# A change to a kernel

A Trainium2 kernel in Tile for eight cores. Each change is traced through the code before it is run; then its result is given, and at the end why.

## The inputs

From the reference program:

~~~python
D_MODEL = 2048
BATCH = 1
SEQ = 256
DEPTH = 1
CHUNK = 64
Q_BLOCK = 128
MEM_LEN = 256
EPS = 1e-6
CONV_WIDTH = 1024
SHORT_CONV_K = 3
DIFF_HEADS = 8
DIFF_QK_DIM = 64
DIFF_V_DIM = 2 * DIFF_QK_DIM
DIFF_QK_WIDTH = DIFF_HEADS * 2 * DIFF_QK_DIM
DIFF_WIDTH = DIFF_HEADS * DIFF_V_DIM
CROSS_HEADS = 4
CROSS_HEAD_DIM = 256
CROSS_WIDTH = CROSS_HEADS * CROSS_HEAD_DIM
N_BRANCH = 3
D_FF = 5632
FFN_CONV_K = 3
IN_SPLITS = (CONV_WIDTH, CONV_WIDTH, CONV_WIDTH, DIFF_QK_WIDTH, DIFF_QK_WIDTH, DIFF_WIDTH, CROSS_WIDTH)
IN_WIDTH = sum(IN_SPLITS)
IN_OFFSETS = tuple(int(o) for o in np.cumsum(IN_SPLITS)[:-1])
kernel_name = "hybrid_gated_conv_diffattn_memxattn_block"
_drawn_inputs = setup_float32
def setup_float32(seed: int = 0) -> dict:
    key = jax.random.key(0)
    ks = jax.random.split(key, 26)
    def nrm(k, shape, scale):
        return jax.random.normal(k, shape, jnp.float32) * scale
    def gain(k, shape):
        return 1.0 + 0.05 * jax.random.normal(k, shape, jnp.float32)
    L, D = DEPTH, D_MODEL
    return {
        "x": nrm(ks[0], (BATCH, SEQ, D), 1.0),
        "mem": nrm(ks[1], (BATCH, MEM_LEN, D), 1.0),
        "g_mix_pre": gain(ks[2], (L, D)),
        "w_in": nrm(ks[3], (L, D, IN_WIDTH), D ** -0.5),
        "w_gate": nrm(ks[4], (L, D, N_BRANCH * D), D ** -0.5),
        "b_gate": nrm(ks[5], (L, N_BRANCH * D), 0.02),
        "conv_w": nrm(ks[6], (L, SHORT_CONV_K, CONV_WIDTH), SHORT_CONV_K ** -0.5),
        "w_conv_out": nrm(ks[7], (L, CONV_WIDTH, D), CONV_WIDTH ** -0.5),
        "lambda_q1": nrm(ks[8], (L, DIFF_QK_DIM), 0.1),
        "lambda_k1": nrm(ks[9], (L, DIFF_QK_DIM), 0.1),
        "lambda_q2": nrm(ks[10], (L, DIFF_QK_DIM), 0.1),
        "lambda_k2": nrm(ks[11], (L, DIFF_QK_DIM), 0.1),
        "g_diff_sub": gain(ks[12], (L, DIFF_V_DIM)),
        "w_diff_out": nrm(ks[13], (L, DIFF_WIDTH, D), DIFF_WIDTH ** -0.5),
        "g_mem": gain(ks[14], (L, D)),
        "w_mem_kv": nrm(ks[15], (L, D, 2 * CROSS_WIDTH), D ** -0.5),
        "w_cross_out": nrm(ks[16], (L, CROSS_WIDTH, D), CROSS_WIDTH ** -0.5),
        "w_o": nrm(ks[17], (L, D, D), D ** -0.5),
        "g_mix_post": gain(ks[18], (L, D)),
        "g_ffn_pre": gain(ks[19], (L, D)),
        "w_up": nrm(ks[20], (L, D, 2 * D_FF), D ** -0.5),
        "ffn_conv_w": nrm(ks[21], (L, FFN_CONV_K, 2 * D_FF), FFN_CONV_K ** -0.5),
        "w_down": nrm(ks[22], (L, D_FF, D), D_FF ** -0.5),
        "g_ffn_post": gain(ks[23], (L, D)),
    }
def setup_float32(seed=0):
    import zlib
    import numpy as np
    out = dict(_drawn_inputs(seed))
    spreads = {}
    factors = {'b_gate': 8.0, 'lambda_k1': 8.0, 'lambda_q2': 8.0, 'g_mem': 8.0}
    for name, (base, spread) in spreads.items():
        noise = np.random.default_rng([zlib.crc32(name.encode()), seed]).standard_normal(out[name].shape)
        drawn = base * np.exp(spread * noise) if base else spread * noise
        out[name] = __import__('jax').numpy.asarray(drawn.astype(out[name].dtype))
    for name, factor in factors.items():
        out[name] = (out[name] * factor).astype(out[name].dtype)
    return out
def setup_inputs():
    return {k: jnp.asarray(v).astype(jnp.bfloat16) for k, v in setup_float32(0).items()}
~~~

## The kernel

This version passes the check below.

~~~python
from contextlib import ExitStack
from concourse import bass, mybir
from concourse.libnrt import PhysicalAddress, get_dma_mask_from_physical, logical_to_physical_core_id
from concourse.masks import make_identity
BF = mybir.dt.bfloat16
F32 = mybir.dt.float32
ACT = mybir.ActivationFunctionType
ALU = mybir.AluOpType
AX = mybir.AxisListType
GROUPS = [list(range(8))]
EPS = 1e-6
def input_shard_spec():
    ax = ("core_a", "core_b", "hbm")
    return {
        "x": (None, None, ax),
        "mem": (None, None, ax),
        "g_mem": (None, ax),
        "conv_w": (None, None, ax),
        "w_conv_out": (None, None, ax),
        "w_diff_out": (None, None, ax),
        "w_cross_out": (None, None, ax),
        "w_o": (None, None, ax),
        "w_down": (None, None, ax),
        "g_ffn_post": (None, ax),
        "g_mix_post": (None, ax),
    }
def kernel(tc, ins, outs):
    nc = tc.nc
    V, S, G, T, SY = nc.vector, nc.scalar, nc.gpsimd, nc.tensor, nc.sync
    es = ExitStack()
    es.enter_context(tc.manual_schedule(engines={mybir.EngineType.PE, mybir.EngineType.DVE, mybir.EngineType.Activation, mybir.EngineType.Pool}))
    P = es.enter_context(tc.tile_pool(name="persist", bufs=1))
    PS = es.enter_context(tc.tile_pool(name="ps", bufs=8, space=bass.MemoryType.PSUM))
    def psum(dtype=F32):
        n = 512 if dtype == F32 else 1024
        return PS.tile([128, n], dtype, tag="ps", name="ps")
    def tt(out, a, b, op, eng=None):
        return (eng or V).tensor_tensor(out=out, in0=a, in1=b, op=op)
    def ts(out, a, s1, s2, op0, op1=None):
        if op1 is None:
            return V.tensor_scalar(out=out, in0=a, scalar1=s1, scalar2=None, op0=op0)
        return V.tensor_scalar(out=out, in0=a, scalar1=s1, scalar2=s2, op0=op0, op1=op1)
    def stt(out, a, s, b, op0, op1):
        return V.scalar_tensor_tensor(out=out, in0=a, scalar=s, in1=b, op0=op0, op1=op1)
    def act(out, a, f, **kw):
        return S.activation(out=out, in_=a, func=f, **kw)
    pid = SY.partition_id()
    pair_col = pid * 128 + (pid % 2) * 896
    GX = P.tile([128, 40, 256], BF, name="GX")
    Gt = GX[:, 0:24, :].rearrange("p (b r) f -> p b r f", b=3)
    Mt = GX[:, 24:40, :].rearrange("p (r h) (j f) -> p r h j f", h=2, j=2)
    G01 = GX[:, 0:32, :].rearrange("p (g h r) (c f) -> p g h r c f", g=2, h=2, c=2)
    G2 = GX[:, 32:40, :].rearrange("p a b -> p (a b)").rearrange("p (h r f) -> p h r f", h=2, r=8)
    def ga(b, r, h):
        return G2[:, h, r, :] if b == 2 else G01[:, b // 3, h, r, b % 3, :]
    Zt = P.tile([128, 8, 2, 2, 128], BF, name="Zt")
    Sx = P.tile([128, 2, 256], F32, name="Sx")
    STG = P.tile([128, 2, 8, 1], F32, name="STG")
    STB = P.tile([128, 2, 8, 2], F32, name="STB")
    STX = P.tile([128, 2, 8, 2], F32, name="STX")
    msx = P.tile([128, 2], F32, name="msx")
    WO3 = P.tile([128, 24, 256], BF, name="wout")
    w_out = [WO3[:, i * 8:i * 8 + 8, :] for i in range(3)]
    X2 = WO3[:, 0:16, :].rearrange("p (r t) f -> p r t f", t=2)
    w_o = P.tile([128, 16, 256], BF, name="wo")
    Ft = w_o.rearrange("p (r t) f -> p r t f", t=2)
    SSx = P.tile([128, 2, 8, 2], F32, name="SSx")
    GH = P.tile([128, 4, 256], BF, name="GH")
    w_up = [P.tile([128, 8, 1408], BF, name="wup0"), None]
    xg2 = P.tile([128, 16, 256], BF, name="xg2")
    PT = P.tile([128, 128], F32, name="PT")
    PRa = P.tile([18, 128], BF, name="PRa")
    PRm = P.tile([16, 128], BF, name="PRm")
    PRb = P.tile([64, 128], BF, name="PRb")
    idb = P.tile([128, 128], BF, name="idb")
    idf = P.tile([128, 128], F32, name="idf")
    onesf = P.tile([128, 128], F32, name="onesf")
    onesb = P.tile([128, 128], BF, name="onesb")
    rbc = P.tile([128, 256], F32, name="rbc")
    rA = P.tile([128, 2, 128], BF, name="rA")
    r2 = P.tile([128, 2, 128], F32, name="r2")
    rT = P.tile([128, 2], F32, name="rT")
    half = P.tile([128, 8], F32, name="halfc")
    xoT = P.tile([128, 2, 256], BF, name="xoT")
    gpost = P.tile([128, 256], BF, name="gpost")
    gates = P.tile([128, 6, 256], BF, name="gates")
    mT = P.tile([128, 2, 2, 128], BF, name="mT")
    zb = P.tile([128, 2, 2, 128], BF, name="zb")
    qz = P.tile([128, 2, 256], BF, name="qz")
    kT = P.tile([128, 256], BF, name="kT")
    XV = P.tile([128, 256], BF, name="XV")
    xq = P.tile([128, 256], BF, name="xq")
    kc = P.tile([128, 256], BF, name="kc")
    XM = P.tile([128, 256], BF, name="XM")
    ccn = P.tile([128, 256], BF, name="ccn")
    cvn = P.tile([128, 256], BF, name="cvn")
    GW = P.tile([128, 48, 256], BF, name="GW")
    w_g = [GW[:, i * 16:i * 16 + 16, :] for i in range(3)]
    w_dn = GW[:, 0:40, :].rearrange("p (b c) n -> p b c n", b=5)
    w_dh = GW[:, 40:44, :]
    xg = P.tile([128, 16, 256], BF, name="xg")
    h2 = xg.rearrange("p a f -> p (a f)").rearrange("p (h k f) -> p h k f", h=2, k=16)
    ot = xg.rearrange("p a f -> p (a f)").rearrange("p (t d) -> p t d", t=2)
    ecm = tc.tile_pool(name="early", bufs=1)
    E = ecm.__enter__()
    xo = E.tile([128, 2, 256], BF, name="xo")
    memo = E.tile([128, 2, 256], BF, name="memo")
    lam4 = E.tile([1, 4, 64], BF, name="lam4")
    w_pr = [E.tile([128, 16, 256], BF, name=f"wpr{i}") for i in range(3)]
    w_cb = E.tile([128, 16, 128], BF, name="wcb")
    R = [E.tile([128, 2, 256], BF, name=f"rp{i}") for i in range(4)]
    w_pr.append(E.tile([128, 16, 256], BF, name="wpr3"))
    moT = E.tile([128, 2, 256], BF, name="moT")
    memT = GX[:, 24:40, :]
    inflight = []
    params = []
    win = [6.0]
    SYNC = mybir.DependencyInfo(mybir.DependencyClass.Sync, mybir.DependencyReason.DATA)
    def wload(out, in_, cost):
        ins_ = SY.dma_start(out=out, in_=in_)
        tot = cost
        for prev, c in reversed(inflight):
            if tot + c > win[0]:
                tc.add_manual_dep(ins_.ins, prev, SYNC, reason="bounded prefetch")
                break
            tot += c
        inflight.append((ins_.ins.name, cost))
        if params:
            params.pop(0)()
    def load_row(eng, dst, n):
        eng.dma_start(out=dst, in_=ins[n][0].rearrange("(a b) -> a b", b=128))
    def load_pair(i, part=range(4)):
        src_, off = ((ins["w_in"], 3072), (ins["w_in"], 5120), (ins["w_mem_kv"], 0), (ins["w_in"], 1024))[i]
        src = src_[0].rearrange("(k p) c -> p k c", p=128)[:, :, bass.ds(pair_col + off, 256)]
        for q in part:
            ks = slice(q * 4, q * 4 + 4) if i else slice(q % 2 * 8 + q // 2, q % 2 * 8 + 8, 2)
            wload(w_pr[i][:, ks], src[:, ks], 0.79)
    def load_cb():
        src = ins["w_in"][0].rearrange("(k p) c -> p k c", p=128)[:, :, bass.ds(pid * 128, 128)]
        for q in range(4):
            wload(w_cb[:, q * 4:q * 4 + 4], src[:, q * 4:q * 4 + 4], 0.73)
    def load_gate(i):
        src = ins["w_gate"][0].rearrange("(k p) c -> p k c", p=128)[:, :, bass.ds(pid * 256 + i * 2048, 256)]
        for q in range(4):
            wload(w_g[i][:, q * 4:q * 4 + 4], src[:, q * 4:q * 4 + 4], 0.79)
    R_MIX, R_MEM, R_FFN, R_BG, R_CW, R_SUB, R_GO, R_FG, R_FV, R_FH, R_GF = 0, 16, 32, 64, 70, 73, 74, 76, 91, 106, 109
    S.dma_start(out=xo[:], in_=ins["x"][0].rearrange("(t p) d -> p t d", p=128))
    load_row(S, PRa[0:16], "g_mix_pre")
    S.dma_start(out=PRa[16:18], in_=ins["g_mem"][0].rearrange("(a b) -> a b", b=128))
    make_identity(nc, idb[:])
    V.memset(PRb[:], 0.0)
    V.memset(onesf[:], 1.0)
    make_identity(nc, idf[:])
    G.memset(half[:], -0.5)
    V.memset(onesb[:], 1.0)
    V.memset(qz[64:128, 0, :], 0.0)
    V.memset(qz[0:64, 1, :], 0.0)
    B0 = 64
    fcw = ins["ffn_conv_w"][0].rearrange("t (h c) -> t h c", h=2)
    def prow(r, n, src):
        SY.dma_start(out=PRb[r - B0:r - B0 + n, :], in_=src)
    def fold(src):
        return src.rearrange("(a b) -> a b", b=128)
    load_pair(0, (0, 1, 2))
    win[0] = 3.3
    c1cm = tc.collective(replica_groups=GROUPS, sems=80, shared_outs=[X2, Ft, SSx[:], GH[:], STX[:], xg2[:], GX[:], Zt[:], Sx[:], STG[:], STB[:], qz[:], kT[:], XV[:], xq[:], kc[:], XM[:], ccn[:], cvn[:]])
    c1 = c1cm.__enter__()
    sent = {}
    def send(cc, sem, pieces, to=range(8)):
        n_eng = 16 // len(to)
        for arm in tc.SwitchCoreId([mybir.EngineType.Pool], n=256):
            me = arm.logical % 8
            base = arm.logical - me
            phys = [logical_to_physical_core_id(base + r, arm.node_id_4 & 1, trn_type="TRN2") for r in range(8)]
            taken, tr = 0, []
            reach = {d: get_dma_mask_from_physical(phys[me], phys[d]) for d in (me ^ t for t in to)}
            for d in sorted(reach, key=lambda d: bin(reach[d]).count("1")):
                free = reach[d] & ~taken
                mask = sum(1 << e for e in [e for e in range(16) if free >> e & 1][:n_eng])
                taken |= mask
                pa = PhysicalAddress.from_phys(phys[d])
                mine = [(src, bass.Dst(dst, rid=pa.rid, pnc=pa.pnc, write_sem=cc.sems[sem].sem)) for src, dst in pieces(me, d)]
                if len(mine) == 1:
                    tr.append(bass.RemoteDMATransfer(dma_engine_mask=mask, srcs=[mine[0][0]], dsts=[mine[0][1]], alu_op=0))
                else:
                    tr.append(bass.RemoteDMATransfer(dma_engine_mask=mask, pieces=[([bass.Src(s_)], [d_]) for s_, d_ in mine], alu_op=0))
            local = cc.sems[len(cc.sems) // 2 + sem]
            cc.remote_dma_fused(tr, local_sem=local)
        sent[id(cc), sem] = [src for d in range(2) for src, _ in pieces(d, d ^ to[0])]
        return 16
    def finish(cc, sems):
        for sem in sems:
            cc.wait_inc(cc.sems[len(cc.sems) // 2 + sem], 16, acquire_for_writing=sent[id(cc), sem], block_collective=True)
    def allgather(cc, dst, src, sem, acq):
        inc = send(cc, sem, lambda me, d: [(src, dst(me))])
        cc.wait_inc(cc.sems[sem], inc, acquire=[acq])
    def col(r):
        return PT[:, r:r + 1]
    own = E.tile([128, 2, 2], F32, name="own")
    def own_stats(i, src, dve):
        for t in range(2):
            junk = E.tile([128, 256], BF, tag=f"junk{i}", name="junk")
            if dve:
                V.scalar_tensor_tensor(out=junk[:], in0=src[:, t], scalar=1.0, in1=src[:, t], op0=ALU.mult, op1=ALU.mult, accum_out=own[:, i, t:t + 1])
            else:
                act(junk[:], src[:, t], ACT.Square, accum_out=own[:, i, t:t + 1])
    def own_T(src):
        p = psum(BF)
        for j in range(2):
            for t in range(2):
                T.transpose(p[:, j * 256 + t * 128:j * 256 + t * 128 + 128], src[:, t, j * 128:(j + 1) * 128], idb[:])
        return p
    def norm_stat(rc, ms, i):
        sq = E.tile([128, 2], F32, tag="sq", bufs=2, name="sq")
        V.tensor_reduce(out=sq[:], in_=STX[:, i].rearrange("p r t -> p t r"), axis=AX.X, op=ALU.add)
        ts(ms, sq[:], 1.0 / 2048, EPS, ALU.mult, ALU.add)
        tt(rc, ms, half[:, 0:2], ALU.pow, eng=G)
    def bcast(dst, c, n):
        dg = E.tile([128, 2, 128], F32, tag="diag", name="diag")
        for t in range(2):
            ts(dg[:, t, :], idf[:], c[:, t:t + 1], None, ALU.mult)
        p = psum()
        for t in range(2):
            T.matmul(p[:, t * 128:(t + 1) * 128], lhsT=onesf[:], rhs=dg[:, t, :], start=True, stop=True)
        act(dst, p[:, 0:256], ACT.Copy)
    EO = [k for j in range(2) for k in range(j, 16, 2)]
    def proj(w, src, p, cols=slice(0, 128)):
        for k in range(16):
            T.matmul(p, lhsT=w[:, k, cols], rhs=src[:, k, :], start=(k == 0), stop=(k == 15))
    def spin(n):
        w = psum()
        for _ in range(n):
            T.matmul(w[:, 0:128], lhsT=idb[:], rhs=idb[:], start=True, stop=True)
    S.preload_act_table(ACT.Exp)
    spin(24)
    px = [psum(BF) for _ in range(2)]
    for j in range(2):
        for t in range(2):
            T.transpose(px[j][:, t * 128:t * 128 + 128], xo[:, t, j * 128:(j + 1) * 128], idb[:])
    own_stats(0, xo, False)
    V.tensor_copy(out=xoT[:, 0], in_=px[0][:, 0:256])
    inc = send(c1, 16, lambda me, d: [(xoT[:, 0], xg2[:, 2 * me])])
    c1.wait_inc(c1.sems[16], inc, acquire=[xg2[:, 0:16:2]])
    mark = V.tensor_copy(out=xoT[:, 1], in_=px[1][:, 0:256])
    inc = send(c1, 9, lambda me, d: [(xoT[:, 1, 0:128], xg2[:, 2 * me + 1, 0:128])])
    c1.wait_inc(c1.sems[9], inc, acquire=[xg2[:, 1:16:2, 0:128]])
    inc = send(c1, 39, lambda me, d: [(xoT[:, 1, 128:256], xg2[:, 2 * me + 1, 128:256]), (own[:, 0], STX[:, 0, me])])
    c1.wait_inc(c1.sems[39], inc, acquire=[xg2[:, 1:16:2, 128:256], STX[:, 0]])
    inflight.clear()
    inflight.append((mark.ins.name, 9.0))
    wload(memo[:], ins["mem"][0].rearrange("(t p) d -> p t d", p=128), 0.36)
    load_pair(0, (3,))
    load_row(SY, PRm[0:16], "g_ffn_pre")
    for i, n in enumerate(("lambda_q1", "lambda_k1", "lambda_q2", "lambda_k2")):
        G.dma_start(out=lam4[:, i, :], in_=ins[n][:, :])
    G.dma_start(out=PRb[R_SUB - B0:R_SUB - B0 + 1, :], in_=ins["g_diff_sub"][:, :])
    G.dma_start(out=PRb[R_CW - B0:R_CW - B0 + 3, :], in_=ins["conv_w"][0])
    G.dma_start(out=PRb[R_GO - B0:R_GO - B0 + 2, :], in_=fold(ins["g_mix_post"][0]))
    params += [lambda i=i: prow(R_BG + 2 * i, 2, fold(ins["b_gate"][0][bass.ds(pid * 256 + i * 2048, 256)])) for i in range(3)]
    params.append(lambda: prow(R_GF, 2, fold(ins["g_ffn_pre"][0][bass.ds(pid * 256, 256)])))
    for r, h in ((R_FG, 0), (R_FV, 1)):
        for t in range(3):
            params.append(lambda r=r, h=h, t=t: prow(r + 5 * t, 5, fold(fcw[t, h, bass.ds(pid * 704, 640)])))
    for h in range(2):
        params.append(lambda h=h: SY.dma_start(out=PRb[R_FH - B0:R_FH - B0 + 3, h * 64:h * 64 + 64], in_=fcw[:, h, bass.ds(pid * 704 + 640, 64)]))
    load_pair(1)
    load_pair(2)
    load_pair(3)
    load_cb()
    load_gate(1)
    load_gate(2)
    load_gate(0)
    for i, n in ((1, "w_diff_out"), (2, "w_cross_out"), (0, "w_conv_out")):
        src = ins[n][0].rearrange("(k p) c -> p k c", p=128)
        for q in range(2):
            wload(w_out[i][:, q * 4:q * 4 + 4], src[:, q * 4:q * 4 + 4], 0.79)
    wov = ins["w_o"][0].rearrange("(k p) c -> p k c", p=128)
    for q in range(4):
        wload(w_o[:, q * 4:q * 4 + 4], wov[:, q * 4:q * 4 + 4], 0.79)
    upv = ins["w_up"][0].rearrange("(k p) c -> p k c", p=128)
    def load_up_a():
        for k in range(0, 16, 2):
            for lo, off in ((0, 0), (768, 5632)):
                wload(w_up[k // 8][:, k % 8:k % 8 + 2, lo:lo + 384], upv[:, k:k + 2, bass.ds(pid * 704 + off, 384)], 0.59)
    def load_up_b():
        for k in range(0, 16, 2):
            for lo, n, off, c in ((384, 320, 384, 0.5), (1152, 256, 5632 + 384, 0.4)):
                wload(w_up[k // 8][:, k % 8:k % 8 + 2, lo:lo + n], upv[:, k:k + 2, bass.ds(pid * 704 + off, n)], c)
            if k % 4 == 2:
                wload(w_up[k // 8][:, k % 8 - 2:k % 8 + 2, 704:768], upv[:, k - 2:k + 2, bass.ds(pid * 704 + 5632 + 640, 64)], 0.37)
    ptp = psum(BF)
    T.transpose(ptp[:, 0:18], PRa[:], idb[0:18, 0:18])
    V.tensor_copy(out=PT[:, 0:18], in_=ptp[:, 0:18])
    spin(40)
    def scale_x(j, tok):
        for i, k in enumerate(range(j, 16, 2)):
            if i % 3 < 2:
                ts(xg[:, k, tok], xg2[:, k, tok], col(R_MIX + k), None, ALU.mult)
            else:
                act(xg[:, k, tok], xg2[:, k, tok], ACT.Copy, scale=col(R_MIX + k))
    scale_x(0, slice(0, 256))
    pp = psum()
    def pair0(ks, tok, cs=range(2)):
        for c in cs:
            for k in ks:
                T.matmul(pp[:, c * 256 + tok.start:c * 256 + tok.stop], lhsT=w_pr[0][:, k, c * 128:c * 128 + 128], rhs=xg[:, k, tok],
                         start=(k == 0 and c == 0), stop=(k == 15), skip_group_check=True)
    pair0(EO[:8], slice(0, 256), (0,))
    px = own_T(memo)
    pair0(EO[:8], slice(0, 256), (1,))
    own_stats(1, memo, False)
    scale_x(1, slice(0, 128))
    pair0(EO[8:], slice(0, 128))
    for j in range(2):
        ts(moT[:, j], px[:, j * 256:(j + 1) * 256], col(R_MEM + j), None, ALU.mult)
    norm_stat(rT[:], msx[:], 0)
    inc = send(c1, 15, lambda me, d: [(moT.rearrange("p a b -> p (a b)"), memT[:, 2 * me:2 * me + 2].rearrange("p a b -> p (a b)")), (own[:, 1], STX[:, 1, me])])
    c1.wait_inc(c1.sems[15], inc, acquire=[memT, STX[:, 1]])
    scale_x(1, slice(128, 256))
    pair0(EO[8:], slice(128, 256))
    rM = E.tile([128, 2], F32, name="rM")
    msm = E.tile([128, 2], F32, name="msm")
    rmb = E.tile([128, 256], F32, name="rmb")
    lp = E.tile([1, 2, 64], F32, name="lp")
    ls = E.tile([1, 2], F32, name="ls")
    le = E.tile([1, 4], F32, name="le")
    nlam = E.tile([128, 1], F32, name="nlam")
    vv = E.tile([128, 2, 128], BF, name="vv")
    pd = E.tile([128, 2, 2, 256], BF, name="pd")
    G.memset(pd[:], 0.0)
    def pair_mm(i, src):
        ps2 = psum()
        for c in range(2):
            proj(w_pr[i], src, ps2[:, c * 256:(c + 1) * 256], slice(c * 128, c * 128 + 128))
        return ps2
    def pair_send(i, ps2, rb, dsts, acq):
        tt(R[i][:], ps2[:].rearrange("p (c f) -> p c f", c=2), rb[:].unsqueeze(1).broadcast_to([128, 2, 256]), ALU.mult)
        inc = send(c1, 10 + i, lambda me, d: dsts(me % 2, R[i][:, d % 2]), to=[0, 1])
        c1.wait_inc(c1.sems[10 + i], inc, acquire=acq)
    bcast(rbc[:], rT, "r")
    ptp = psum(BF)
    T.transpose(ptp[:, 0:16], PRm[:], idb[0:16, 0:16])
    pair_send(0, pp, rbc, lambda kind, r: [(r[0:64], qz[0:64, 0]), (r[64:128], qz[64:128, 1])] if kind == 0 else [(r, kT[:])], [qz[:], kT[:]])
    V.tensor_copy(out=PT[:, 32:48], in_=ptp[:, 0:16])
    for i in range(2):
        tt(lp[:, i, :], lam4[:, 2 * i, :], lam4[:, 2 * i + 1, :], ALU.mult)
    V.tensor_reduce(out=ls[:], in_=lp[:], axis=AX.X, op=ALU.add)
    act(le[:, 0:2], ls[:], ACT.Exp)
    tt(le[:, 2:3], le[:, 1:2], le[:, 0:1], ALU.subtract)
    ts(le[:, 2:3], le[:, 2:3], -0.2, None, ALU.add)
    hb = P.tile([128, 6], F32, name="hb")
    ggo = P.tile([128, 2], F32, name="ggo")
    go5 = P.tile([128, 2], F32, name="go5")
    HS = [slice(0, 128), slice(128, 256)]
    gps = {}
    def gate_mm(b, h, p=None, js=range(2)):
        p = gps[b, h] = gps.get((b, h)) or (psum() if p is None else p)
        for j in js:
            for k in range(16):
                T.matmul(p[:, j * 128:(j + 1) * 128], lhsT=w_g[b][:, k, j * 128:(j + 1) * 128], rhs=xg[:, k, HS[h]],
                         start=(k == 0), stop=(k == 15))
    def gate_ev(b, h):
        gt = P.tile([128, 2, 128], F32, tag="gt", bufs=2, name="gth")
        tt(gt[:], gps[b, h][:, 0:256].rearrange("p (j f) -> p j f", j=2), rbc[:, HS[h]].unsqueeze(1).broadcast_to([128, 2, 128]), ALU.mult)
        for j in range(2):
            act(gates[:, b * 2 + j, HS[h]], gt[:, j], ACT.Tanh, scale=0.5, bias=hb[:, b * 2 + j:b * 2 + j + 1])
    def gate_half(b, h):
        gate_mm(b, h)
        gate_ev(b, h)
    pp = pair_mm(1, xg)
    pair_send(1, pp, rbc, lambda kind, r: [(r, XV[:] if kind == 0 else xq[:])], [XV[:], xq[:]])
    pl = psum()
    T.matmul(pl[:, 0:1], lhsT=onesf[0:1, :], rhs=le[:, 2:3], start=True, stop=True)
    V.tensor_copy(out=nlam[:], in_=pl[:, 0:1])
    norm_stat(rM[:], msm[:], 1)
    dgm = E.tile([128, 2, 128], F32, tag="diag", name="dgm")
    for t in range(2):
        ts(dgm[:, t, :], idf[:], rM[:, t:t + 1], None, ALU.mult)
    pscore = []
    for t2 in range(2):
        nk = 128 * (t2 + 1)
        p = psum()
        pv = p.rearrange("p (c k) -> p c k", c=2)
        for c2_ in range(2):
            T.matmul(pv[:, c2_, 0:nk], lhsT=qz[:, c2_, t2 * 128:(t2 + 1) * 128], rhs=kT[:, 0:nk], start=True, stop=True)
        pscore.append(pv)
    mx = E.tile([128, 2, 2], F32, name="mx")
    nb = E.tile([128, 2, 2], F32, name="nb")
    sm = E.tile([128, 2, 2], F32, name="sm")
    rs = E.tile([128, 2, 2], F32, name="rs")
    aa = E.tile([128, 2, 256], BF, name="aa")
    aT = E.tile([128, 2, 256], BF, name="aT")
    def soft(t):
        nk = 128 * (t + 1)
        pv = pscore[t]
        for hh in range(2):
            n = nk - 64 + 64 * hh
            hs = slice(hh * 64, hh * 64 + 64)
            V.tensor_reduce(out=mx[hs, t, :], in_=pv[hs, :, 0:n], axis=AX.X, op=ALU.max)
        ts(nb[:, t, :], mx[:, t, :], -0.125, None, ALU.mult)
        for hh in range(2):
            n = nk - 64 + 64 * hh
            hs = slice(hh * 64, hh * 64 + 64)
            for c in range(2):
                act(pd[hs, t, c, 0:n], pv[hs, c, 0:n], ACT.Exp, scale=0.125, bias=nb[hs, t, c:c + 1], accum_out=sm[hs, t, c:c + 1])
    def soft2(t):
        nk = 128 * (t + 1)
        V.reciprocal(out=rs[:, t, :], in_=sm[:, t, :])
        tt(rs[:, t, 1:2], rs[:, t, 1:2], nlam[:], ALU.mult)
        ta = P.tile([128, 256], F32, tag="gt", bufs=2, name="ta")
        ts(ta[:, 0:nk], pd[:, t, 1, 0:nk], rs[:, t, 1:2], None, ALU.mult)
        stt(aa[:, t, 0:nk], pd[:, t, 0, 0:nk], rs[:, t, 0:1], ta[:, 0:nk], ALU.mult, ALU.add)
    soft(0)
    pm = psum()
    proj(w_pr[2], memT, pm[:, 0:256], slice(0, 128))
    pq = psum()
    for t in range(2):
        T.matmul(pq[:, t * 128:(t + 1) * 128], lhsT=onesf[:], rhs=dgm[:, t, :], start=True, stop=True)
    act(rmb[:], pq[:, 0:256], ACT.Copy)
    proj(w_pr[2], memT, pm[:, 256:512], slice(128, 256))
    soft(1)
    pair_send(2, pm, rmb, lambda kind, r: [(r, kc[:] if kind == 0 else XM[:])], [kc[:], XM[:]])
    soft2(0)
    soft2(1)
    vc = E.tile([128, 2, 128], BF, name="vc")
    def token_major(dst, src):
        p = psum(BF)
        for t in range(2):
            T.transpose(p[:, t * 128:(t + 1) * 128], src[:, t * 128:(t + 1) * 128], idb[:])
        act(dst.rearrange("p a b -> p (a b)"), p[:, 0:256], ACT.Copy)
    so = E.tile([128, 2], F32, name="so")
    ro = E.tile([128, 2], F32, name="ro")
    jk = E.tile([128, 128], BF, name="jk")
    on = E.tile([128, 2, 128], BF, name="on")
    token_major(vv, XV)
    pp = psum()
    proj(w_pr[3], xg, pp[:, 0:256], slice(0, 128))
    def pair3b(ks):
        for k in ks:
            T.matmul(pp[:, 256:512], lhsT=w_pr[3][:, k, 128:256], rhs=xg[:, k, :], start=(k == 0), stop=(k == 15))
    pair3b(range(0, 8))
    p2 = psum(BF)
    T.transpose(p2[:, 0:128], aa[:, 0, 0:128], idb[:])
    for kb in range(2):
        T.transpose(p2[:, 128 + kb * 128:256 + kb * 128], aa[:, 1, kb * 128:(kb + 1) * 128], idb[:])
    V.tensor_copy(out=aT[:, 0, :], in_=p2[:, 0:256])
    V.tensor_copy(out=aT[:, 1, 128:256], in_=p2[:, 256:384])
    So = E.tile([128, 2, 256], F32, name="So")
    p = psum()
    for t2 in range(2):
        T.matmul(p[:, t2 * 256:(t2 + 1) * 256], lhsT=xq[:, t2 * 128:(t2 + 1) * 128], rhs=kc[:], start=True, stop=True)
    act(So.rearrange("p a b -> p (a b)"), p[:], ACT.Copy)
    inc = send(c1, 0, lambda me, d: [(So[:], Sx[:])], to=[1])
    c1.wait_inc(c1.sems[0], inc, acquire=[Sx[:]])
    pair3b(range(8, 16))
    pso = psum()
    for t in range(2):
        for kb in range(t + 1):
            T.matmul(pso[:, t * 128:(t + 1) * 128], lhsT=aT[:, kb, t * 128:(t + 1) * 128], rhs=vv[:, kb, :], start=(kb == 0), stop=(kb == t))
    for t in range(2):
        act(jk[:], pso[:, t * 128:(t + 1) * 128], ACT.Square, accum_out=so[:, t:t + 1])
    ts(so[:], so[:], 1.0 / 128, EPS, ALU.mult, ALU.add)
    tt(ro[:], so[:], half[:, 0:2], ALU.pow, eng=G)
    for t in range(2):
        ts(on[:, t, :], pso[:, t * 128:(t + 1) * 128], ro[:, t:t + 1], 0.8, ALU.mult, ALU.mult)
    pair_send(3, pp, rbc, lambda kind, r: [(r, ccn[:] if kind == 0 else cvn[:])], [ccn[:], cvn[:]])
    cbn = E.tile([128, 256], BF, name="cbn")
    pcb = psum()
    proj(w_cb, xg, pcb[:, 0:256])
    p = psum(BF)
    for t2 in range(2):
        T.transpose(p[:, t2 * 128:(t2 + 1) * 128], on[:, t2, :], idb[:])
    ptp = psum(BF)
    T.transpose(ptp[:, 0:64], PRb[:], idb[0:64, 0:64])
    V.tensor_copy(out=PT[:, 64:128], in_=ptp[:, 0:64])
    ts(hb[:], PT[:, R_BG:R_BG + 6], 0.5, None, ALU.mult)
    ts(go5[:], PT[:, R_GO:R_GO + 2], 0.5, None, ALU.mult)
    tt(ggo[:], go5[:], PT[:, R_GF:R_GF + 2], ALU.mult)
    dT = E.tile([128, 256], BF, name="dT")
    ts(dT[:], p[:, 0:256], col(R_SUB), None, ALU.mult)
    allgather(c1, lambda r: Gt[:, 1, r], dT[:], 1, Gt[:, 1])
    token_major(vc, XM)
    gate_mm(1, 0)
    Ss = E.tile([128, 2, 256], F32, tag="pd", name="Ss")
    cmx = E.tile([128, 2], F32, name="cmx")
    csm = E.tile([128, 2], F32, name="csm")
    pc = Ss
    pb = E.tile([128, 2, 256], BF, name="pb")
    pT = E.tile([128, 2, 256], BF, name="pT")
    uu = E.tile([128, 258], BF, name="uu")
    cT = P.tile([128, 256], BF, name="cT")
    oT = P.tile([128, 256], BF, name="oT")
    G.memset(uu[:, 0:2], 0.0)
    def send_half(b, src, h, sem):
        allgather(c1, lambda r: Gt[:, b, r, HS[h]], src[:, HS[h]], sem, Gt[:, b, :, HS[h]])
    cy = P.tile([128, 256], F32, tag="gt", bufs=2, name="cy")
    for t in range(2):
        tt(Ss[:, t, :], So[:, t, :], Sx[:, t, :], ALU.add)
        V.tensor_reduce(out=cmx[:, t:t + 1], in_=Ss[:, t, :], axis=AX.X, op=ALU.max)
        ts(cmx[:, t:t + 1], cmx[:, t:t + 1], -0.0625, None, ALU.mult)
        act(pc[:, t, :], Ss[:, t, :], ACT.Exp, scale=0.0625, bias=cmx[:, t:t + 1], accum_out=csm[:, t:t + 1])
    tt(cbn[:], pcb[:, 0:256], rbc[:], ALU.mult)
    tt(uu[:, 2:258], ccn[:], cvn[:], ALU.mult)
    V.reciprocal(out=csm[:, 0:1], in_=csm[:, 0:1])
    ts(cy[:], uu[:, 2:258], col(R_CW + 2), None, ALU.mult)
    ts(pb[:, 0, :], pc[:, 0, :], csm[:, 0:1], None, ALU.mult)
    V.reciprocal(out=csm[:, 1:2], in_=csm[:, 1:2])
    stt(cy[:], uu[:, 1:257], col(R_CW + 1), cy[:], ALU.mult, ALU.add)
    ts(pb[:, 1, :], pc[:, 1, :], csm[:, 1:2], None, ALU.mult)
    stt(cy[:], uu[:, 0:256], col(R_CW), cy[:], ALU.mult, ALU.add)
    tt(cT[:], cy[:], cbn[:], ALU.mult)
    gate_mm(2, 0)
    p = psum(BF)
    for kb in range(2):
        for t in range(2):
            T.transpose(p[:, kb * 256 + t * 128:kb * 256 + t * 128 + 128], pb[:, t, kb * 128:(kb + 1) * 128], idb[:])
    act(pT.rearrange("p a b -> p (a b)"), p[:, 0:512], ACT.Copy)
    send_half(0, cT, 0, 3)
    gate_mm(0, 0, js=(0,))
    p = psum()
    for kb in range(2):
        T.matmul(p[:, 0:256], lhsT=vc[:, kb, :], rhs=pT[:, kb, :], start=(kb == 0), stop=(kb == 1))
    act(oT[:], p[:, 0:256], ACT.Copy)
    gate_mm(0, 0, js=(1,))
    send_half(2, oT, 0, 2)
    gate_ev(1, 0)
    gate_ev(2, 0)
    gate_ev(0, 0)
    for k in range(16):
        ts(xg2[:, k, :], xg2[:, k, :], col(R_FFN + k), None, ALU.mult)
    finish(c1, (16, 9, 39, 15, 10, 11, 12, 13, 0, 1, 2, 3))
    ecm.__exit__(None, None, None)
    L = es.enter_context(tc.tile_pool(name="late", bufs=1, reuse_waits="tile"))
    w_up[1] = L.tile([128, 8, 1408], BF, name="wup1")
    win[0] = 2.6
    load_up_a()
    load_up_b()
    wload(gpost[:], ins["g_ffn_post"][0].partition_broadcast(128), 0.2)
    dnv = ins["w_down"][0].rearrange("(c r) n -> c r n", r=704)
    mps = {}
    def branch(h, b, p):
        if b == 1:
            mps[h] = L.tile([128, 3, 2, 128], F32, tag="mp", bufs=2, name="mp")
        for j in range(2):
            for k in range(8):
                T.matmul(p[:, j * 128:(j + 1) * 128], lhsT=w_out[b][:, k, j * 128:(j + 1) * 128], rhs=Gt[:, b, k, HS[h]],
                         start=(k == 0), stop=(k == 7))
        stt(mps[h][:, b], gates[:, b * 2:b * 2 + 2, HS[h]], 1.0, p[:, 0:256].rearrange("p (j f) -> p j f", j=2), ALU.add, ALU.mult)
    def branch_add(h):
        tt(mps[h][:, 1], mps[h][:, 1], mps[h][:, 2], ALU.add)
    def branch_mm(h, j, p):
        for k in range(8):
            T.matmul(p[:, 0:128], lhsT=w_out[0][:, k, j * 128:(j + 1) * 128], rhs=Gt[:, 0, k, HS[h]],
                     start=(k == 0), stop=(k == 7))
    def branch_out(h, j, p):
        mp = mps[h]
        stt(mp[:, 0, j], gates[:, j, HS[h]], 1.0, p[:, 0:128], ALU.add, ALU.mult)
        tt(mT[:, h, j], mp[:, 1, j], mp[:, 0, j], ALU.add)
        allgather(c1, lambda r: Mt[:, r, h, j], mT[:, h, j], 4 + h + 15 * j, Mt[:, :, h, j])
    branch(0, 1, psum())
    gate_mm(1, 1, js=(0,))
    branch(0, 2, psum())
    branch_add(0)
    gate_mm(1, 1, js=(1,))
    for j in range(2):
        p = psum()
        branch_mm(0, j, p)
        branch_out(0, j, p)
    send_half(2, oT, 1, 17)
    send_half(0, cT, 1, 18)
    gate_ev(1, 1)
    gate_half(2, 1)
    zg = L.tile([128, 2, 2, 128], BF, name="zg")
    epsc = L.tile([128, 1], F32, name="epsc")
    G.memset(epsc[:], EPS)
    prs = []
    rc = L.tile([128, 2], F32, name="rc")
    rq = L.tile([128, 2], F32, name="rq")
    st = L.tile([128, 2, 1], F32, name="st")
    stb = L.tile([128, 2, 2], F32, name="stb")
    B = [psum() for _ in range(8)]
    pm = B[2]
    def wo(h, pz):
        pa = pm[:, h * 4:h * 4 + 4]
        for q in range(2):
            for j in range(2):
                for k in range(q, 16, 2):
                    T.matmul(pz[j][:, 0:128], lhsT=w_o[:, k, j * 128:(j + 1) * 128], rhs=Mt[:, k // 2, h, k % 2, :],
                             start=(k == 0), stop=(k == 15))
        pr = L.tile([128, 3, 2, 128], BF, tag="pr", bufs=2, name="pr")
        prs.append(pr)
        ts(zb[:, h, 0, :], pz[0][:, 0:128], ggo[:, 0:1], None, ALU.mult)
        for j in range(2):
            act(pr[:, 0, j], pz[j][:, 0:128], ACT.Square, scale=0.5)
        ts(zb[:, h, 1, :], pz[1][:, 0:128], ggo[:, 1:2], None, ALU.mult)
        def z_send(j):
            allgather(c1, lambda r: Zt[:, r, h, j], zb[:, h, j], 6 + h + 15 * j, Zt[:, :, h, j])
        z_send(0)
        for j in range(2):
            T.matmul(pa[:, 0:1], lhsT=pr[:, 0, j, :], rhs=onesb[:, 0:1], start=(j == 0), stop=(j == 1))
        V.tensor_copy(out=st[:, h, 0:1], in_=pa[:, 0:1])
        allgather(c1, lambda r: STG[:, h, r, 0:1], st[:, h, 0:1], 23 + h, STG[:, h])
        z_send(1)
    def wo_prod(h, pz):
        pr = prs[h]
        for j in range(2):
            ts(zg[:, h, j, :], pz[j][:, 0:128], go5[:, j:j + 1], None, ALU.mult)
        tt(pr[:, 1], zg[:, h], xoT[:, :, HS[h]], ALU.mult)
        return tt(pr[:, 2], zg[:, h], zg[:, h], ALU.mult)
    def wo_stat2(h):
        pa = pm[:, h * 4:h * 4 + 4]
        for q in (1, 2):
            for j in range(2):
                T.matmul(pa[:, q:q + 1], lhsT=prs[h][:, q, j, :], rhs=onesb[:, 0:1], start=(j == 0), stop=(j == 1))
        V.tensor_copy(out=stb[:, h], in_=pa[:, 1:3])
        allgather(c1, lambda r: STB[:, h, r], stb[:, h], 8 + 6 * h, STB[:, h])
    def combine_pre(h):
        sg = L.tile([128, 4], F32, tag="sg", bufs=2, name="sg")
        V.tensor_reduce(out=sg[:, 0:1], in_=STG[:, h, :, 0], axis=AX.X, op=ALU.add)
        ts(sg[:, 1:2], sg[:, 0:1], 1.0 / 2048, EPS, ALU.mult, ALU.add)
        tt(rc[:, h:h + 1], sg[:, 1:2], half[:, 0:1], ALU.pow, eng=G)
    dgbs = {}
    def combine_dg(h):
        dgbs[h] = L.tile([128, 128], BF, tag="dgb", bufs=2, name="dgb")
        ts(dgbs[h][:], idb[:], rc[:, h:h + 1], None, ALU.mult)
    def combine_mm(h):
        pa = pm[:, 128 + h * 128:256 + h * 128]
        T.matmul(pa, lhsT=onesb[:], rhs=dgbs[h][:], start=True, stop=True)
        act(rA[:, h, :], pa, ACT.Copy)
    def combine2(h, between=()):
        steps = list(between)
        sb = L.tile([128, 2], F32, tag="sb", bufs=2, name="sb")
        tq = L.tile([128, 1], F32, tag="tq", bufs=2, name="tq")
        rch = rc[:, h:h + 1]
        for f in (lambda: V.tensor_reduce(out=sb[:], in_=STB[:, h].rearrange("p r q -> p q r"), axis=AX.X, op=ALU.add),
                  lambda: tt(tq[:], sb[:, 1:2], rch, ALU.mult),
                  lambda: stt(tq[:], sb[:, 0:1], 2.0, tq[:], ALU.mult, ALU.add),
                  lambda: tt(tq[:], tq[:], rch, ALU.mult),
                  lambda: stt(tq[:], tq[:], 1.0 / 2048, msx[:, h:h + 1], ALU.mult, ALU.add)):
            f()
            if steps:
                steps.pop(0)()
        tt(rq[:, h:h + 1], tq[:], half[:, 0:1], ALU.pow, eng=G)
    dgfs = {}
    def combine2b_dg(h):
        dgfs[h] = L.tile([128, 128], F32, tag="dgf", bufs=2, name="dgf")
        ts(dgfs[h][:], idf[:], rq[:, h:h + 1], None, ALU.mult)
    def combine2b(h):
        pa = pm[:, 128 + h * 128:256 + h * 128]
        T.matmul(pa, lhsT=onesf[:], rhs=dgfs[h][:], start=True, stop=True)
        act(r2[:, h, :], pa, ACT.Copy)
    def h2_steps(h, k, n):
        zr = L.tile([128, 4, 128], BF, tag="zr", bufs=2, name="zr")
        zin = Zt[:, k // 2:(k + n) // 2, h]
        return (lambda: tt(zr[:, 0:n].rearrange("p (r j) f -> p r j f", j=2), zin, rA[:, h, :].unsqueeze(1).unsqueeze(1).broadcast_to([128, n // 2, 2, 128]), ALU.mult),
                lambda: tt(h2[:, h, k:k + n, :], zr[:, 0:n], xg2[:, k:k + n, HS[h]], ALU.add))
    def make_h2(h, k, n):
        for f in h2_steps(h, k, n):
            f()
    un = L.tile([128, 11, 258], BF, name="un")
    G.memset(un[:, :, 0:2], 0.0)
    def lw(k, lo):
        return w_up[k // 8][:, k % 8, lo:lo + 128]
    avs = {}
    FG, FV, FH = R_FG, R_FV, R_FH
    class Blk:
        def __init__(self, b, h, p):
            self.b, self.h, self.p = b, h, p
            self.nc_ = 2 if b < 5 else 1
            self.pool = (h, b) in ((0, 0), (0, 1), (0, 2), (0, 3), (1, 0), (1, 1))
            self.taps = ([[col(FG + 5 * t + b) for t in range(3)], [col(FV + 5 * t + b) for t in range(3)]]
                         if b < 5 else [[col(FH + t) for t in range(3)]])
        def s1(self):
            b, o, n = self.b, self.h * 128, self.nc_
            i = 2 * b
            if n == 2:
                tt(un[:, i:i + 2, o + 2:o + 130], self.p.rearrange("p (c f) -> p c f", c=2),
                   r2[:, self.h, :].unsqueeze(1).broadcast_to([128, 2, 128]), ALU.mult)
            else:
                tt(un[:, i, o + 2:o + 130], self.p, r2[:, self.h, :], ALU.mult)
            self.y2 = L.tile([128, 2, 128], BF, tag="y2", bufs=4, name="y2")
            for c in range(n):
                act(self.y2[:, c], un[:, i + c, o + 2:o + 130], ACT.Copy, scale=self.taps[c][2])
        def s2a(self):
            o, n, i = self.h * 128, self.nc_, 2 * self.b
            y = self.y = L.tile([128, 2, 128], F32, tag="y", bufs=4, name="y")
            th = self.th = L.tile([128, 128], F32, tag="th", bufs=4, name="th")
            mine = range(1 if n == 1 or self.pool else 2)
            for t, prev in ((1, self.y2), (0, y)):
                for c in mine:
                    stt(y[:, c], un[:, i + c, o + t:o + t + 128], self.taps[c][t], prev[:, c], ALU.mult, ALU.add)
            if n == 1:
                act(y[0:64, 1], y[64:128, 0], ACT.Copy)
                act(th[0:64], y[0:64, 0], ACT.Tanh, scale=0.5)
                return
            act(th[:], y[:, 0], ACT.Tanh, scale=0.5)
            if self.pool:
                yv = L.tile([128, 2, 128], F32, tag="yv", bufs=3, name="yv")
                for t in range(2):
                    act(yv[:, t], un[:, i + 1, o + t:o + t + 128], ACT.Copy, scale=self.taps[1][t])
                tt(yv[:, 0], yv[:, 0], yv[:, 1], ALU.add, eng=G)
                tt(y[:, 1], yv[:, 0], self.y2[:, 1], ALU.add, eng=G)
        def s2b(self):
            b, h, n, y, th = self.b, self.h, self.nc_, self.y, self.th
            if n == 1:
                stt(th[0:64], th[0:64], 1.0, y[0:64, 0], ALU.add, ALU.mult)
                ah = L.tile([64, 128], BF, tag="ah", bufs=2, name="ah")
                tt(ah[:], th[0:64], y[0:64, 1], ALU.mult)
                allgather(c1, lambda r: GH[64 * (r % 2):64 * (r % 2) + 64, r // 2, HS[h]], ah[:], 28 + h * 4, GH[:, :, HS[h]])
                return
            stt(th[:], th[:], 1.0, y[:, 0], ALU.add, ALU.mult)
            g_ = b // 3
            eng = G if self.pool else V
            if b == 2:
                av = L.tile([128, 128], BF, tag="av2", bufs=2, name="av2")
                tt(av[:], th[:], y[:, 1], ALU.mult, eng=eng)
                allgather(c1, lambda r: G2[:, h, r], av[:], 26 + h * 4, G2[:, h])
            elif (h, g_) == (1, 1):
                av = L.tile([128, 128], BF, tag="av3", bufs=2, name="av3")
                tt(av[:], th[:], y[:, 1], ALU.mult, eng=eng)
                allgather(c1, lambda r: G01[:, g_, h, r, b % 3], av[:], 31 if b == 3 else 37, G01[:, g_, h, :, b % 3])
            else:
                if b in (0, 3):
                    avs[h, g_] = L.tile([128, 2, 128], BF, tag="av", bufs=3, name="av")
                av = avs[h, g_]
                tt(av[:, b % 3], th[:], y[:, 1], ALU.mult, eng=eng)
                if b % 3 == 1:
                    allgather(c1, lambda r: G01[:, g_, h, r], av[:], 25 + h * 4 + g_ * 2, G01[:, g_, h])
    blks = {}
    def s1(h, b):
        blks[h, b] = Blk(b, h, acc(h, b))
        blks[h, b].s1()
    def s2a(h, b):
        blks[h, b].s2a()
    def s2b(h, b):
        blks[h, b].s2b()
    UPB = {(0, 0): (5, 0), (0, 1): (5, 256), (0, 2): (6, 0), (0, 3): (0, 0), (0, 4): (1, 0), (0, 5): (0, 256),
           (1, 0): (7, 0), (1, 1): (5, 0), (1, 2): (6, 256), (1, 3): (3, 0), (1, 4): (4, 0), (1, 5): (7, 256)}
    def acc(h, b):
        i, lo = UPB[h, b]
        return B[i][:, lo:lo + (256 if b < 5 else 128)]
    def up(h, b, ks):
        for c in range(2 if b < 5 else 1):
            for k in ks:
                T.matmul(acc(h, b)[:, c * 128:c * 128 + 128], lhsT=lw(k, c * 768 + b * 128 if b < 5 else 640), rhs=h2[:, h, k, :],
                         start=(k == 0 and (h == 1 or b not in (1, 5)) and c == 0), stop=(k == 15), skip_group_check=True)
    x2T = L.tile([128, 2, 256], BF, name="x2T")
    x2o = L.tile([128, 2, 256], BF, name="x2o")
    zr2 = L.tile([128, 2, 128], F32, name="zr2")
    def x2_step(i):
        hh = i // 2
        if i % 2 == 0:
            tt(zr2[:], zg[:, hh], rA[:, hh, :].unsqueeze(1).broadcast_to([128, 2, 128]), ALU.mult, eng=G)
        else:
            tt(x2T[:, :, HS[hh]], zr2[:], xoT[:, :, HS[hh]], ALU.add, eng=G)
    def fill(n):
        for _ in range(n):
            T.matmul(B[7][:, 384:512], lhsT=idb[:], rhs=idb[:], start=True, stop=True)
    def x2_own(t):
        px = B[4 - t][:, 0:512].bitcast(BF)
        for j in range(2):
            T.transpose(px[:, j * 128:j * 128 + 128], x2T[:, j, HS[t]], idb[:])
        act(x2o[:, t], px[:, 0:256], ACT.Copy)
        allgather(c1, lambda r: X2[:, r, t], x2o[:, t], 33 + 3 * t, X2[:, :, t])
    wo(0, B[0:2])
    branch(1, 1, B[3])
    branch(1, 2, B[4])
    gate_mm(0, 1, B[7])
    for b in range(5):
        src = dnv[:, b * 128:(b + 1) * 128, :].rearrange("c p n -> p c n")
        for q in range(2):
            wload(w_dn[:, b, q * 4:q * 4 + 4], src[:, q * 4:q * 4 + 4], 0.79)
    for h in range(2):
        wload(w_dh[h * 64:h * 64 + 64], dnv[h::2, 640:704, :].rearrange("c p n -> p c n"), 0.37)
    combine_pre(0)
    branch_add(1)
    combine_dg(0)
    combine_mm(0)
    branch_mm(1, 0, B[3])
    gate_ev(0, 1)
    make_h2(0, 0, 2)
    make_h2(0, 2, 2)
    branch_out(1, 0, B[3])
    branch_mm(1, 1, B[4])
    make_h2(0, 4, 4)
    branch_out(1, 1, B[4])
    make_h2(0, 8, 4)
    wo_prod(0, B[0:2])
    x2_step(0)
    x2_step(1)
    make_h2(0, 12, 4)
    for q in range(0, 8, 4):
        for b in range(3):
            up(0, b, range(q, q + 4))
    wo_stat2(0)
    wo(1, B[3:5])
    for b in range(3):
        up(0, b, range(8, 12))
    combine2(0)
    combine2b_dg(0)
    wo_prod(1, B[3:5])
    up(0, 0, range(12, 16))
    up(0, 2, range(12, 16))
    combine2b(0)
    up(0, 1, range(12, 16))
    s1(0, 0)
    wo_stat2(1)
    s1(0, 2)
    for b in range(3, 6):
        up(0, b, range(0, 4))
    combine_pre(1)
    s1(0, 1)
    s2a(0, 0)
    for b in range(3, 6):
        up(0, b, range(4, 8))
    combine_dg(1)
    combine_mm(1)
    for b in range(3, 6):
        up(0, b, range(8, 12))
    x2_step(2)
    x2_step(3)
    s2b(0, 0)
    s2a(0, 2)
    up(0, 3, range(12, 16))
    combine2(1, (lambda: make_h2(1, 0, 4), lambda: s1(0, 3), lambda: make_h2(1, 4, 4)))
    up(0, 4, range(12, 16))
    up(0, 5, range(12, 16))
    x2_own(0)
    x2_own(1)
    s2b(0, 2)
    make_h2(1, 8, 4)
    combine2b_dg(1)
    make_h2(1, 12, 4)
    s1(0, 4)
    s2a(0, 1)
    s1(0, 5)
    s2b(0, 1)
    for q in range(0, 8, 4):
        for b in range(3):
            up(1, b, range(q, q + 4))
    combine2b(1)
    s2a(0, 3)
    up(1, 0, range(8, 16))
    s1(1, 0)
    s2b(0, 3)
    s2a(0, 4)
    up(1, 2, range(8, 16))
    s1(1, 2)
    s2b(0, 4)
    s2a(0, 5)
    s2a(1, 0)
    s2b(0, 5)
    up(1, 1, range(8, 16))
    s1(1, 1)
    s2b(1, 0)
    prev = 2
    for cur, after in ((1, 3), (3, 4), (4, 5)):
        up(1, after, range(16))
        s2a(1, prev)
        s1(1, after)
        s2b(1, prev)
        prev = cur
    s2a(1, 4)
    s2a(1, 5)
    s2b(1, 4)
    s2b(1, 5)
    S.preload_act_table(ACT.Sqrt)
    ov = outs[0][0].rearrange("(t p) d -> p t d", p=128)
    pay = L.tile([128, 2, 256], BF, name="pay")
    ss = L.tile([128, 2, 2], F32, name="ssd")
    G.memset(ss[:], 0.0)
    def down_out(t, p, j0, n, sem):
        jd = L.tile([128, 256], BF, tag="jd", bufs=2, name="jd")
        lo = j0 * 128
        act(jd[:, 0:n * 128], p[:, 0:n * 128], ACT.Square, scale=0.5, accum_out=ss[:, t, j0:j0 + 1])
        stt(pay[:, t, lo:lo + n * 128], p[:, 0:n * 128], 0.5, gpost[:, lo:lo + n * 128], ALU.mult, ALU.mult)
        dst = slice(j0, j0 + n)
        src = ss[:, t, dst]
        inc = send(c1, sem, lambda r, d: [(pay[:, t, lo:lo + n * 128], Ft[:, r, t, lo:lo + n * 128]), (src, SSx[:, t, r, dst])])
        c1.wait_inc(c1.sems[sem], inc, acquire=[Ft[:, :, t, lo:lo + n * 128], SSx[:, t, :, dst]])
    def down0(p):
        for b in range(5):
            for c in range(8):
                T.matmul(p[:, 0:256], lhsT=ga(b, c, 0), rhs=w_dn[:, b, c, :], start=(b == 0 and c == 0), stop=False)
        for c in range(4):
            T.matmul(p[:, 0:256], lhsT=GH[:, c, HS[0]], rhs=w_dh[:, c, :], start=False, stop=(c == 3))
        down_out(0, p, 0, 2, 34)
    def down1(ps):
        def mm(lhsT, rhs, js, **kw):
            for j in js:
                T.matmul(ps[j][:, 0:128], lhsT=lhsT, rhs=rhs[:, j * 128:j * 128 + 128], **kw)
        for b in (2, 0, 1):
            for c in range(8):
                mm(ga(b, c, 1), w_dn[:, b, c, :], (0, 1), start=(b == 2 and c == 0), stop=False)
        for j in range(2):
            for b in (3, 4):
                for c in range(8):
                    mm(ga(b, c, 1), w_dn[:, b, c, :], (j,), start=False, stop=False)
            for c in range(4):
                mm(GH[:, c, HS[1]], w_dh[:, c, :], (j,), start=False, stop=(c == 3))
            down_out(1, ps[j], j, 1, 35 + 3 * j)
    sts = [L.tile([128, 3], F32, name=f"st3_{t}") for t in range(2)]
    def final_stat(t):
        V.tensor_reduce(out=sts[t][:, 0:1], in_=SSx[:, t].rearrange("p r j -> p (r j)"), axis=AX.X, op=ALU.add)
        act(sts[t][:, 2:3], sts[t][:, 0:1], ACT.Sqrt, scale=1.0 / 2048, bias=epsc[:, 0:1])
    def final_rec(t):
        V.reciprocal(out=sts[t][:, 2:3], in_=sts[t][:, 2:3])
    def final(t):
        r = sts[t][:, 2:3]
        ov4 = ot[:, t, :].rearrange("p (r f) -> p r f", f=256)
        tm = L.tile([128, 8, 256], BF, tag="tm", bufs=2, name="tm")
        def out(lo, hi, eng=SY):
            eng.dma_start(out=ov[:, t, lo * 256:hi * 256], in_=ot[:, t, lo * 256:hi * 256])
        ts(tm[:, 7], Ft[:, 7, t], r, None, ALU.mult)
        act(tm[:, 2:4], Ft[:, 2:4, t], ACT.Copy, scale=r)
        act(tm[:, 4:6], Ft[:, 4:6, t], ACT.Copy, scale=r)
        ts(tm[:, 0:2], Ft[:, 0:2, t], r, None, ALU.mult)
        ts(tm[:, 6], Ft[:, 6, t], r, None, ALU.mult)
        for q in (7, 6):
            tt(ov4[:, q], tm[:, q], X2[:, q, t, :], ALU.add, eng=G)
        tt(ov4[:, 0:2], tm[:, 0:2], X2[:, 0:2, t, :], ALU.add)
        if t:
            out(0, 2)
        tt(ov4[:, 2:4], tm[:, 2:4], X2[:, 2:4, t, :], ALU.add)
        out(2 if t else 0, 4)
        if not t:
            final_stat(1)
        tt(ov4[:, 4:6], tm[:, 4:6], X2[:, 4:6, t, :], ALU.add)
        if t:
            out(4, 6)
            out(6, 8, S)
        else:
            final_rec(1)
            out(4, 8)
    down0(psum())
    down1([psum(), psum()])
    final_stat(0)
    final_rec(0)
    final(0)
    final(1)
    finish(c1, (17, 18, 4, 5, 6, 7, 8, 14, 19, 20, 21, 22, 23, 24) + tuple(range(25, 39)))
    c1cm.__exit__(None, None, None)
    es.close()
~~~

## The check

Each version is built for the chip and then run in the instruction-level simulator with its race detector on. The run must end, and the outputs must be finite and agree with the reference within bounds. A version can fail by a data race, a semaphore race, a deadlock, NaN or inf, wrong values, a read of memory that it has not written, or a refusal by the build. The simulator fills memory that was never written with NaN and refuses most reads of bytes that still belong to an earlier tile. Tile gives a tile its slot at its first write; tiles of one tag take their slots in the order in which the code first writes them, while other ready work may be reordered; a deadlock over slots is found when the kernel is built. The race detector takes semaphore waits and drains, with what follows from them, as order. Queue order serves between TensorE's matmuls and transposes, except in the row-tile case below; on another engine it does not order a compute instruction's write after an earlier compute instruction's read, whatever the distance. It also counts as data races, when nothing orders them, two engines on one PSUM bank and 32-partition quadrant, reads included; two matmuls from different row tiles of one tiling mode into one bank and quadrant; and two Pool instructions in which different Q7 cores both read or both write the same 16 partitions, the cores being counted from each operand's start partition. Most reads of SBUF or PSUM bytes last written under another tensor's name are refused, padding included.

## Change 1, to the kernel above

~~~diff
--- before.py
+++ after.py
@@ -869,36 +869,39 @@
     pay = L.tile([128, 2, 256], BF, name="pay")
     ss = L.tile([128, 2, 2], F32, name="ssd")
     G.memset(ss[:], 0.0)
-    def down_out(t, p, j0, n, sem):
+    def down_out(t, p, j, lo, hi, sem):
+        n = hi - lo
         jd = L.tile([128, 256], BF, tag="jd", bufs=2, name="jd")
-        lo = j0 * 128
-        act(jd[:, 0:n * 128], p[:, 0:n * 128], ACT.Square, scale=0.5, accum_out=ss[:, t, j0:j0 + 1])
-        stt(pay[:, t, lo:lo + n * 128], p[:, 0:n * 128], 0.5, gpost[:, lo:lo + n * 128], ALU.mult, ALU.mult)
-        dst = slice(j0, j0 + n)
-        src = ss[:, t, dst]
-        inc = send(c1, sem, lambda r, d: [(pay[:, t, lo:lo + n * 128], Ft[:, r, t, lo:lo + n * 128]), (src, SSx[:, t, r, dst])])
-        c1.wait_inc(c1.sems[sem], inc, acquire=[Ft[:, :, t, lo:lo + n * 128], SSx[:, t, :, dst]])
+        src = ss[:, t, j:j + 1]
+        cols = slice(lo, hi)
+        def square():
+            act(jd[:, 0:n], p[:, 0:n], ACT.Square, scale=0.5, accum_out=src)
+        def scale():
+            stt(pay[:, t, cols], p[:, 0:n], 0.5, gpost[:, cols], ALU.mult, ALU.mult)
+        def y_piece(r):
+            return (pay[:, t, cols], Ft[:, r, t, cols])
+        def s_piece(r):
+            return (src, SSx[:, t, r, j:j + 1])
+        square()
+        scale()
+        inc = send(c1, sem, lambda r, d: [y_piece(r), s_piece(r)])
+        c1.wait_inc(c1.sems[sem], inc, acquire=[Ft[:, :, t, cols], SSx[:, t, :, j:j + 1]])
     def down0(p):
         for b in range(5):
             for c in range(8):
                 T.matmul(p[:, 0:256], lhsT=ga(b, c, 0), rhs=w_dn[:, b, c, :], start=(b == 0 and c == 0), stop=False)
         for c in range(4):
             T.matmul(p[:, 0:256], lhsT=GH[:, c, HS[0]], rhs=w_dh[:, c, :], start=False, stop=(c == 3))
-        down_out(0, p, 0, 2, 34)
+        down_out(0, p, 0, 0, 256, 34)
     def down1(ps):
-        def mm(lhsT, rhs, js, **kw):
-            for j in js:
-                T.matmul(ps[j][:, 0:128], lhsT=lhsT, rhs=rhs[:, j * 128:j * 128 + 128], **kw)
-        for b in (2, 0, 1):
-            for c in range(8):
-                mm(ga(b, c, 1), w_dn[:, b, c, :], (0, 1), start=(b == 2 and c == 0), stop=False)
-        for j in range(2):
-            for b in (3, 4):
+        for j, (lo, hi) in enumerate(((0, 176), (176, 256))):
+            n = hi - lo
+            for b in (2, 0, 1, 3, 4):
                 for c in range(8):
-                    mm(ga(b, c, 1), w_dn[:, b, c, :], (j,), start=False, stop=False)
+                    T.matmul(ps[j][:, 0:n], lhsT=ga(b, c, 1), rhs=w_dn[:, b, c, lo:hi], start=(b == 2 and c == 0), stop=False)
             for c in range(4):
-                mm(GH[:, c, HS[1]], w_dh[:, c, :], (j,), start=False, stop=(c == 3))
-            down_out(1, ps[j], j, 1, 35 + 3 * j)
+                T.matmul(ps[j][:, 0:n], lhsT=GH[:, c, HS[1]], rhs=w_dh[:, c, lo:hi], start=False, stop=(c == 3))
+            down_out(1, ps[j], j, lo, hi, 35 + 3 * j)
     sts = [L.tile([128, 3], F32, name=f"st3_{t}") for t in range(2)]
     def final_stat(t):
         V.tensor_reduce(out=sts[t][:, 0:1], in_=SSx[:, t].rearrange("p r j -> p (r j)"), axis=AX.X, op=ALU.add)
~~~

### Trace

1. The hunks, in order.
 - `down_out` takes `(t, p, j, lo, hi, sem)` instead of `(t, p, j0, n, sem)`. `n` becomes a column count and `cols = slice(lo, hi)`. It touches tag `jd` (2 slots), `ss`, `pay`, `gpost`, `Ft`, `SSx` and one semaphore per call.
 - `src` and its destination change from `ss[:, t, dst]` and `SSx[:, t, r, dst]`, with `dst = slice(j0, j0 + n)`, to `ss[:, t, j:j + 1]` and `SSx[:, t, r, j:j + 1]`. The acquire list follows.
 - The square, the scaling and the two pieces move into small inner functions.
 - `down0` calls `down_out(0, p, 0, 0, 256, 34)`.
 - `down1` splits the columns 176 and 80 instead of 128 and 128. Each part runs all five blocks plus the halves, with no interleaving of the two banks. Semaphores 35 and 38.

2. New closures. `square()` and `scale()` run in place. `lambda r, d: [y_piece(r), s_piece(r)]` is evaluated inside `send`, both in the arm loop and in `sent[...] = [src for d in range(2) for src, _ in pieces(d, d ^ to[0])]`. `t`, `cols`, `src` and `j` are locals of one call, so no later loop trip rebinds them. The sources recorded for `finish` are `pay[:, t, cols]` and `ss[:, t, j:j+1]`, which are the bytes sent. Closed.

3. Matmul shapes in `down1`.
 - First trip: j=0, b=2, c=0, output `ps[0][:, 0:176]`, rhs `w_dn[:, 2, 0, 0:176]`, `start=True`.
 - A middle trip: j=0, b=3, c=4, both flags false.
 - Last of j=0: `GH[:, 3, HS[1]]` with `w_dh[:, 3, 0:176]`, `stop=True`.
 - j=1 writes `ps[1][:, 0:80]` from columns 176:256.

 A width of 176 fp32 is 704 bytes, inside a 2 KiB bank. Each chain opens with one `start=True`, which by the Trainium skill's PSUM page clears bits over the written bank and quadrants. Each chain has its own bank, so one start cannot clear the other's partial sum. The sum covers b = 2, 0, 1, 3, 4 and the half block, the same 44 terms as before. Closed.

4. Does the new order read a gathered operand before its data arrives? The j=0 chain now needs `ga(3, ...)`, `ga(4, ...)` and `GH` before j=1 begins. Those are acquired by `wait_inc` on semaphores 31, 37 and 32, issued in the `s2b` calls ahead of `down1`. Nothing in those sends depends on `down1`, so no cycle arises; PE merely waits earlier. Closed.

5. Evacuation in `down_out`. `act(jd[:, 0:n], p[:, 0:n], ...)` reads the bank on ScalarE, then `stt(pay[:, t, cols], ...)` reads it on VectorE. Two engines read one bank, but Tile serializes a same-bank pair of engines within a tensor, and code order is unchanged. While `ps[0]` is evacuated, PE writes `ps[1]`, another bank. The `jd` tag still gets three tiles over two slots, each accessed by a single ACT instruction. Closed.

6. Operand legality. The bf16 offset 176 is 352 bytes, aligned to the element. `stt` has one PSUM input, `p`, and one SBUF tensor, `gpost`. Pieces are 352 and 160 bytes per partition plus one fp32 of 4 bytes, and single-fp32 pieces were already the form for t=1. `Ft[:, r, 1, 0:176]` and `Ft[:, r, 1, 176:256]` together cover 256 columns, and `final` reads them after both acquires. Closed.

7. Semaphores. The uses remain 34 once, `35 + 3*j` giving 35 and 38 once each, each with `inc` 16. The range `range(25, 39)` in `finish` still covers them, and the local partners 74, 75 and 78 are untouched. Closed.

8. Who writes every byte of `SSx` that `final_stat` reads? The reader is `V.tensor_reduce(out=sts[t][:, 0:1], in_=SSx[:, t].rearrange("p r j -> p (r j)"), ...)`, so for each t it reads 8 ranks times 2 columns, 16 fp32 per partition. The writers after the change:
 - t=1, j=0, semaphore 35: `SSx[:, 1, r, 0:1]` for r = 0..7.
 - t=1, j=1, semaphore 38: `SSx[:, 1, r, 1:2]` for r = 0..7. All 16 are covered.
 - t=0, one call with j=0, semaphore 34: `SSx[:, 0, r, 0:1]` for r = 0..7. Only 8 of 16 are covered.

9. Is column 1 of t=0 filled some other way? Before the change the call was `down_out(0, p, 0, 2, 34)`, so `dst` was `slice(0, 2)` and both columns of `ss[:, 0]` went out. The second held the zero of `G.memset(ss[:], 0.0)`, because the accumulator wrote only `j0:j0 + 1`. The memset stays, but it fills the local `ss`, not `SSx`. Other appearances of `SSx` are its tile, the `shared_outs` list and the acquire; there is no memset of it. No printed line writes `SSx[:, 0, :, 1]`.

10. What do those bytes hold? `SSx` is a tile of pool `persist` (`bufs=1`), opened at the start and kept to the end. The slot belongs to no earlier tile, so the refusal for bytes of an earlier tile does not apply; part of the tile is properly written under its own name. The eight words per partition are simply never written, and by the check's rule they hold NaN.

11. Following it: `final_stat(0)` sums 8 real partial sums and 8 NaN words, so `sts[0][:, 0:1]` is NaN on every partition. `ACT.Sqrt` and `final_rec(0)` keep it NaN. `final(0)` multiplies `Ft[:, :, 0]` by it, and `out` would store NaN in all 128 first tokens. This depends on no schedule.

12. Forecast. Shapes, banks, semaphores and order of the 176/80 split hold. The deciding fault is the narrowed statistics piece for t=0: half of what `final_stat(0)` reads was never delivered. It is certain, and should surface as NaN at that reduction or just after. A report naming it a read of unwritten memory is the nearest alternative, but the stated mechanism for such bytes is a NaN fill rather than a refusal.

Verdict before the run: it produces NaN or inf (chance of passing: 2 in 100).

### Result

The version read memory that it had not written, or went out of bounds.

~~~text
concourse.bass_interp.WorkerFailure: Worker process crashed during simulation: 1 (exit code 1), 3 (exit code 1), 4 (exit code 1), 6 (exit code 1), 8 (exit code 1)
Worker 1 raised RuntimeError: Attempt to read data for sbuf tensor SSx_113 (id: 15) accessed memory that's partially uninitialized
(The other workers' errors are in this exception's `raised`, and on stderr.)
~~~

## Trying a fix

Steps 8 and 9 found it: `SSx_113` (id: 15) is `SSx`, and "partially uninitialized" is column 1 of `SSx[:, 0]`, read by `final_stat(0)`. The narrowed `s_piece` set it off. Sending both columns of `ss[:, 0]` again supplies the zero of `G.memset(ss[:], 0.0)`.

~~~diff
--- before.py
+++ after.py
@@ -874,4 +874,5 @@
         jd = L.tile([128, 256], BF, tag="jd", bufs=2, name="jd")
         src = ss[:, t, j:j + 1]
+        stat = slice(j, j + 1) if t else slice(0, 2)
         cols = slice(lo, hi)
         def square():
@@ -882,9 +883,9 @@
             return (pay[:, t, cols], Ft[:, r, t, cols])
         def s_piece(r):
-            return (src, SSx[:, t, r, j:j + 1])
+            return (ss[:, t, stat], SSx[:, t, r, stat])
         square()
         scale()
         inc = send(c1, sem, lambda r, d: [y_piece(r), s_piece(r)])
-        c1.wait_inc(c1.sems[sem], inc, acquire=[Ft[:, :, t, cols], SSx[:, t, :, j:j + 1]])
+        c1.wait_inc(c1.sems[sem], inc, acquire=[Ft[:, :, t, cols], SSx[:, t, :, stat]])
     def down0(p):
         for b in range(5):
~~~

Semaphore 34 now delivers and acquires two columns for each of 8 ranks, so all 16 words of `SSx[:, 0]` are written; 35 and 38 still fill one column each for t=1. The accumulator keeps one column, and no count, tile or space changes. The 176/80 split has not run to its end yet, so a hidden fault in its 352- and 160-byte pieces is the remaining risk, and a small one. Chance of passing: 93 in 100.

The patched version passed the check.

The run confirms that with both columns of `ss[:, 0]` sent on semaphore 34 the version ends with right values; the patched version was not run on a chip. The patch cures the fault: the missing words get a real zero from the sender. It keeps the 176/80 split and adds no wait. It gives up only the single-column statistics piece for t=0. No other place needs mending. The two hunks were tested together, neither alone.

## Why change 1 failed

The refusal comes at the read itself, before any value is used. Before the change `dst = slice(0, 2)` protected the reduce, since the second word it carried was a zero sent from `ss`. On a chip the sum would take in whatever SBUF held there and could spoil the scale of the first 128 tokens; not run.

The trace in hindsight. The trace reached the real cause, but the form of failure it forecast was not the one reported. Steps 8 and 9 decided it.

Step 10 repeats the check's rule that such words hold NaN, and the message does not contradict it; that fill did not decide the outcome, because the read itself is refused. Step 11 is false for this run in "`sts[0][:, 0:1]` is NaN on every partition": the run stops at the reduce, so no NaN is stored. Step 12 is false in "should surface as NaN at that reduction or just after" and in "a NaN fill rather than a refusal": the message shows a refusal. The check listed a read of unwritten memory as a failure of its own.

The patched version keeps the 176/80 split and passes, which settles the doubts of steps 2 to 7 for the simulator only.

To carry over. When a send is narrowed to fewer columns, compare what it still delivers with the full extent of every read of the destination, including columns that earlier carried only a zero.
